# A change to a kernel

A Trainium2 kernel in raw Bass. Each change is traced through the code before it is run; then its result is given, and at the end why.

## The inputs

From the reference program:

~~~python
D_MODEL = 1024
BATCH = 1
SEQ = 1024
DEPTH = 1
DEC_BATCH = 8
DEC_SEQ = 1
PAST_LEN = 2048
PAGE_SIZE = 128
HEAD_DIM = 64
NSA_HEADS = 8
NSA_GROUPS = 2
HPG = NSA_HEADS // NSA_GROUPS
ROT_DIM = HEAD_DIM // 4
ROPE_THETA = 500000.0
CMP_BLK = 32
CMP_STRIDE = 16
CMP_HID = HEAD_DIM
SLC_BLK = 64
N_SEL = 16
WINDOW = 512
Q_BLK = 128
HG_HEADS = 4
HG_FDIM = 128
HG_IDIM = 128
HG_CHUNK = 64
D_FF = 2816
CONV_W = 3
EPS = 1e-6
NEG = -1e30
NSA_WIDTH = NSA_HEADS * HEAD_DIM
KV_WIDTH = NSA_GROUPS * HEAD_DIM
HG_FWIDTH = HG_HEADS * HG_FDIM
HG_IWIDTH = HG_HEADS * HG_IDIM
IN_SPLITS = (NSA_WIDTH, KV_WIDTH, KV_WIDTH, KV_WIDTH, KV_WIDTH, KV_WIDTH, KV_WIDTH, 3 * NSA_HEADS,
             HG_FWIDTH, HG_FWIDTH, HG_IWIDTH, HG_IWIDTH, D_MODEL, D_MODEL)
N_IN = sum(IN_SPLITS)
kernel_name = 'nsa_hgrn2_gated_hybrid_step'
~~~

The reference program's inputs, by name, type and shape:

~~~text
x_prompt: float32 [1, 1024, 1024]
x_sample: float32 [8, 1, 1024]
cache_cmp_k: float32 [1, 160, 128, 2, 64]
cache_cmp_v: float32 [1, 160, 128, 2, 64]
cache_slc_k: float32 [1, 160, 128, 2, 64]
cache_slc_v: float32 [1, 160, 128, 2, 64]
cache_win_k: float32 [1, 8, 512, 2, 64]
cache_win_v: float32 [1, 8, 512, 2, 64]
state_hgrn: float32 [1, 8, 4, 128, 128]
state_ffn_conv: float32 [1, 8, 2, 2816]
page_table: int32 [8, 16]
c_prompt: float32 [1, 1024]
c_sample: float32 [8, 1024]
ada_w: float32 [1, 1024, 6144]
ada_b: float32 [1, 6144]
norm_attn: float32 [1, 1024]
norm_ffn: float32 [1, 1024]
w_in: float32 [1, 1024, 5400]
q_gain: float32 [1, 64]
k_gain: float32 [1, 3, 64]
cmp_w1: float32 [1, 2, 2048, 64]
cmp_w2: float32 [1, 2, 64, 64]
cmp_pe: float32 [1, 2, 32, 64]
hg_lb: float32 [2, 512]
hg_norm: float32 [1, 128]
w_br_nsa: float32 [1, 512, 1024]
w_br_hg: float32 [1, 512, 1024]
w_out: float32 [1, 1024, 1024]
w_up: float32 [1, 1024, 5632]
conv_w: float32 [1, 3, 2816]
conv_b: float32 [1, 2816]
w_down: float32 [1, 2816, 1024]
~~~

## The kernel

This version passes the check below. Parts that the changes do not touch are left out, as marked.

~~~python
import math
import numpy as np
import concourse.bass as bass
import concourse.mybir as mybir
F32 = mybir.dt.float32
F32R = mybir.dt.float32r
BF16 = mybir.dt.bfloat16
I32 = mybir.dt.int32
U32 = mybir.dt.uint32
U8 = mybir.dt.uint8
ALU = mybir.AluOpType
ACT = mybir.ActivationFunctionType
AX = mybir.AxisListType
P = 128
D = 1024
KT = D // P
SEQ = 1024
NB = 8
TOK = SEQ + NB
TT = SEQ // P
CH = TOK // 3
HD = 64
NH = 8
NG = 2
HPG = NH // NG
CMP_STRIDE = 16
NSUB_P = SEQ // CMP_STRIDE
# ... lines 28 to 31 left out
PAGE = 128
PAGES = PAST // PAGE
SUB_PER_PAGE = PAGE // CMP_STRIDE
# ... lines 35 to 37 left out
WIN = 512
# ... lines 39 to 42 left out
X3 = 4128
# ... lines 44 to 50 left out
class Unit:
    def __init__(self, kind, t, h, lo, n, last):
        self.kind, self.t, self.h, self.lo, self.n, self.last = kind, t, h, lo, n, last
def rows_of(t):
    return P if t < TT else NB
class Chain:
    def __init__(self, sem):
        self.sem, self.base, self.n, self.per = sem, 0, 0, None
    def link(self, eng, ins):
        self.n += 1
        ins.then_inc(self.sem, 1)
        eng.wait_ge(self.sem, self.base + self.n)
    def enter(self, i, per):
        self.before = self.base + self.n
# ... lines 65 to 68 left out
def constants():
    q = np.arange(P)[:, None]
    k = np.arange(P)[None, :]
    add = np.zeros((P, 2, P), np.float32)
# ... lines 73 to 89 left out
    for n in range(7):
        m = 64 >> n
        late = [t for t in range(P) if t % (2 * m) >= m]
# ... lines 93 to 107 left out
def allocate(nc):
# ... lines 109 to 123 left out
    s.ring, s.ring_short = region("ring", 8192)
    s.work, s.work_short = region("work", 25904)
# ... lines 126 to 128 left out
    s.add = sb("add", [P, 2, P], BF16)
# ... lines 130 to 138 left out
    s.gidx = sb("gidx", [P, NB], U32)
    s.psall = nc.alloc_psum_tensor("psall", [P, 8 * 512], F32)
    s.ps = [s.psall[:, 512 * i:512 * (i + 1)] for i in range(8)]
    s.stage_sems = []
    def sem(name):
        s.stage_sems.append(nc.alloc_semaphore(name))
        return s.stage_sems[-1]
    s.sem = sem
    s.dve_chain = Chain(nc.alloc_semaphore("dve_chain"))
# ... lines 148 to 152 left out
    s.ksT = view(s.work, 12384, TOK)
    s.kwT = view(s.work, 13416, TOK)
    s.vkv = view(s.work, 14448, TT + 1, 2, P)
# ... lines 156 to 160 left out
def wait(eng, sem, value):
    if not isinstance(value, int) or value > 0:
        eng.wait_ge(sem, value)
# ... lines 164 to 167 left out
def view(t, start, *shape):
    n = 1
    for x in shape:
        n *= x
    v = t[:, start:start + n]
    if len(shape) == 1:
        return v
    names = "abcdef"[:len(shape)]
    return v.rearrange(f"p ({' '.join(names)}) -> p {' '.join(names)}", **dict(zip(names, shape)))
def bc(ap, shape):
    return ap.to_broadcast(list(shape))
def high(eng, hi, src):
    return eng.tensor_copy(hi, src)
def low(eng, lo, src, hi):
# ... lines 182 to 186 left out
class Norm:
    def __init__(self, s, name, A, shift, t, lo, sq, logs, rstd, part, banks):
        self.s, self.A, self.shift, self.t, self.lo = s, A, shift, t, lo
        self.sq, self.logs, self.rstd, self.part, self.banks = sq, logs, rstd, part, banks
        self.squared, self.summed, self.rstd_ready = (s.sem(f"{name}_{x}") for x in ("squared", "summed", "rstd"))
        self.scaled, self.hi_ready, self.ready = (s.sem(f"{name}_{x}") for x in ("scaled", "hi", "ready"))
# ... lines 193 to 216 left out
    def scale_and_take_low(self, v):
        s, ch, t = self.s, self.s.dve_chain, self.t
        dec = slice(SEQ, TOK)
        part = self.part
# ... lines 221 to 237 left out
    rows = view(s.work, 9216, P)
# ... lines 239 to 369 left out
    ch = s.dve_chain
    ch.link(v, v.tensor_scalar(A[:, :, :], s.mod[:, scale:scale + KT, :], 1.0, None, ALU.add))
    ch.link(v, v.tensor_tensor(A[:, :, :], A[:, :, :], bc(s.vec[:, gain:gain + KT].unsqueeze(2), (P, KT, 9)), ALU.mult))
class TokenMajorWeights:
    def __init__(self, s, T):
        self.groups = ((C_Q, 512), (C_KC, 384), (C_VS, 408), (C_HI, 512))
        home, short = (s.work, s.ring), (s.work_short, s.ring_short)
        self.raw = [view(home[g % 2], 4096, KT, w) for g, (_, w) in enumerate(self.groups)]
        self.hi, self.lo = ([short[g % 2](at, KT, w) for g, (_, w) in enumerate(self.groups)] for at in (0, 4096))
        self.loaded = [s.sem(f"t_w{i}") for i in range(4)]
        self.cut, self.split = s.sem("t_cut"), s.sem("t_split")
        self.w_in = T["w_in"][0].rearrange("(k p) n -> p k n", p=P)
    def load(self, eng, g):
        c, w = self.groups[g]
        eng.dma_start(self.raw[g], self.w_in[:, :, c:c + w]).then_inc(self.loaded[g], 16)
    def take_high(self, v, g):
        v.wait_ge(self.loaded[g], 16)
        high(v, self.hi[g], self.raw[g]).then_inc(self.cut, 1)
# ... lines 388 to 394 stand in the diff
    F = 21576
    sq = [view(s.work, F + 512 * i, 512) for i in range(2)]
# ... lines 397 to 399 left out
    NT = TT + 1
    UNITS = 4 * NT
    n_psum = 3
    mm, act_free, dve_free = s.sem("t_mm"), s.sem("t_act_free"), s.sem("t_dve_free")
    squared, summed, rstd_ready = s.sem("t_squared"), s.sem("t_summed"), s.sem("t_rstd")
    normed, turned, turn_read = s.sem("t_normed"), s.sem("t_turned"), s.sem("t_turn_read")
    copied = s.sem("t_copied")
    sent = [s.sem(f"t_sent{i}") for i in range(3)]
    sent_v = s.sem("t_sent_v")
    with nc.Block() as block:
        @block.gpsimd
        def _(pool):
            weights.take_low(pool, 1)
            for g in (2, 3):
# ... lines 414 to 419 stand in the diff
            for u in range(NT, 3 * NT):
                g, t = u // NT, u % NT
                n = rows_of(t)
                st = qn[u % 3]
                sp.wait_ge(normed, u + 1)
                sp.wait_ge(copied, u + 1)
                rows = slice(t * P, t * P + P)
                flat = lambda a: a.rearrange("t g d -> t (g d)")
                if g == 1:
                    for j, (pr, sa) in enumerate(((T["p_ck"], T["s_ck"]), (T["p_cv"], T["s_cv"]), (T["p_sk"], T["s_sk"]))):
                        dst = flat(pr[0, 0, rows]) if t < TT else flat(sa[0, :, 0])
                        sp.dma_start(dst, st[0:n, j * P:(j + 1) * P]).then_inc(sent[u % 3], 16)
                else:
                    dst = flat(T["p_sv"][0, 0, rows]) if t < TT else flat(T["s_sv"][0, :, 0])
                    sp.dma_start(dst, s.vkv[0:n, t, 0, :]).then_inc(sent_v, 16)
                    if t >= TT - WIN // P:
                        rows = slice((t - TT + WIN // P) * P, (t - TT + WIN // P + 1) * P)
                        dst = flat(T["p_wk"][0, 0, rows]) if t < TT else flat(T["s_wk"][0, :, WIN - 1])
# ... lines 438 to 443 stand in the diff
            sp.wait_ge(sent_v, 16 * (NT + WIN // P + 1 + 2))
            for b in range(3):
                sp.wait_ge(sent[b], 16 * sum((3 if u < 2 * NT else u % NT >= TT - WIN // P)
                                             for u in range(NT, 3 * NT) if u % 3 == b))
        @block.tensor
        def _(pe):
            def turn(u):
                g, t = u // NT, u % NT
# ... lines 452 to 454 left out
                pe.wait_ge(normed, u + 1)
                if u >= 2:
                    pe.wait_ge(turn_read, u - 1)
# ... lines 458 to 462 left out
                else:
                    at = 256 if g == 1 else 0
                    last = pe.transpose(out[:, 0:n], qn[u % 3][0:n, at:at + P], s.ident[0:n, 0:n])
                last.then_inc(turned, 1)
            for u in range(UNITS):
# ... lines 468 to 490 left out
                last.then_inc(mm, 1)
                turn(u - 2)
        @block.scalar
        def _(act):
            ch = s.act_chain
            act.preload_act_table_set("natural_log_exp_and_others")
            def evacuate(u):
# ... lines 498 to 501 left out
                if g == 0:
                    src = view(s.ps[6 + u % 2], 0, HPG, P)[:, :, 0:n]
                    act.activation(s.qT[:, :, cols], src, ACT.Copy).then_inc(turn_read, 1)
                else:
                    dst = s.ksT if g == 1 else s.kwT
                    act.activation(dst[:, cols], s.ps[6 + u % 2][:, 0:n], ACT.Copy).then_inc(turn_read, 1)
            norm.take_high(act)
            for u in range(UNITS):
                g, t = u // NT, u % NT
                n = rows_of(t)
                ps = s.ps[u % n_psum]
                act.wait_ge(mm, u + 1)
                if g == 3:
                    ch.link(act, act.activation(s.vhi[0:n, t, :], ps[0:n, :], ACT.Copy))
                    act.nop().then_inc(act_free, 1)
# ... lines 517 to 522 stand in the diff
                if g == 0:
                    act.activation(sq[u % 2][0:n, :], ps[0:n, :], ACT.Square).then_inc(squared, 1)
                elif g == 1:
                    if u >= NT + 3:
                        act.wait_ge(sent[u % 3], 16 * 3 * ((u - NT) // 3))
                    act.activation(qn[u % 3][0:n, P:2 * P], ps[0:n, P:2 * P], ACT.Copy)
                    act.activation(sq[u % 2][0:n, 0:384], ps[0:n, 0:384], ACT.Square).then_inc(squared, 1)
                else:
                    act.activation(s.vkv[0:n, t, :, :], ps[0:n, 0:512].rearrange("p (a c) -> p a c", a=2)[:, :, 0:P],
# ... lines 532 to 536 left out
                act.nop().then_inc(copied, 1)
# ... lines 538 to 545 left out
        def _(v):
# ... lines 547 to 553 left out
            for u in range(3 * NT):
# ... lines 555 to 560 left out
                if g == 0:
                    kinds, heads, gain, out = NG, HPG, 0, qn[u % 3]
                elif g == 1:
                    kinds, heads, gain, out = 2, NG, 1, qn[u % 3]
                else:
                    kinds, heads, gain, out = 1, NG, 3, qn[u % 3]
# ... lines 567 to 579 left out
                if g >= 1 and u >= NT + 3:
                    done = sum((3 if w < 2 * NT else w % NT >= TT - WIN // P)
                               for w in range(NT, u - 2) if w % 3 == u % 3)
                    v.wait_ge(sent[u % 3], 16 * done)
# ... lines 584 to 589 left out
                for kd in range(kinds):
                    x = dst[:, kd, :, 0:16]
                    a, b = (r[0:n, kd * 128:kd * 128 + heads * 16].rearrange("p (h c) -> p h c", c=16) for r in rot)
                    v.tensor_tensor(a, x, bc(s.rope[0:n, t, 0:16].unsqueeze(1), (n, heads, 16)), ALU.mult)
                    ch.link(v, v.tensor_tensor(b, x, bc(s.rope[0:n, t, 16:32].unsqueeze(1), (n, heads, 16)), ALU.mult))
                    v.tensor_tensor(x[:, :, 0:8], a[:, :, 0:8], b[:, :, 8:16], ALU.subtract)
                    ch.link(v, v.tensor_tensor(x[:, :, 8:16], a[:, :, 8:16], b[:, :, 0:8], ALU.add))
                if g == 2:
                    ga = s.gates[0:n, t, :]
                    ch.link(v, v.tensor_scalar(ga, ga, 1.0, None, ALU.add))
                    ch.link(v, v.reciprocal(ga, ga))
# ... lines 601 to 623 stand in the diff
    pe_terms, pe_read = s.sem("c_pe_terms"), s.sem("c_pe_read")
    def pipeline(eng, first, second, third):
        first(0, 0, NSUB_P)
        first(0, 1, NSUB_P)
        second(0, 0, NSUB_P)
        first(1, 0, NSUB_S)
        second(0, 1, NSUB_P)
        third(0, 0, NSUB_P)
# ... lines 632 to 643 left out
        third(NB, 1, NSUB_S)
    def nothing(q, a, n):
        pass
# ... lines 647 to 668 stand in the diff
                    pool.indirect_dma_start(
                        out=rows[a].rearrange("p t c -> p (t c)"), out_offset=None,
                        in_=src[0].rearrange("n (j t) g d -> (n j) (t g d)", t=CMP_STRIDE),
# ... lines 672 to 680 stand in the diff
                        last = pe.matmul(s.ps[7][0:HD, a:a + 1], w1[:, a, e, r * HD:(r + 1) * HD],
# ... lines 682 to 687 stand in the diff
                    wait(pe, evac_a if bank % 2 else evac_v, 2 * (2 * q + a - 1) + bank // 2 + 1)
                    for j in range(4):
                        last = pe.transpose(s.ps[bank][:, j * P:j * P + n], rows[a][0:n, 4 * bank + j, :],
                                            s.ident[0:n, 0:n])
                    last.then_inc(turned, 1)
            def mix(q, a, n):
                pe.wait_ge(evac_a, 2 * (2 * q + a) + 2)
                pe.wait_ge(evac_v, 2 * (2 * q + a) + 2)
                wait(pe, summed, 2 * q + a - 1)
# ... lines 697 to 700 left out
            def make(q, a, n):
                m = n - 1
                pe.wait_ge(gelu, 2 * q + a + 1)
                wait(pe, placed, 2 * q + a - 1)
# ... lines 705 to 713 left out
        def evacuate(eng, copy, done, banks):
            def run(q, a, n):
                wait(eng, mixed, 2 * q + a - 1)
                for bank in banks:
                    eng.wait_ge(turned, 4 * (2 * q + a) + bank + 1)
                    src = view(s.ps[bank], 0, 2, 2, P)
# ... lines 720 to 726 left out
        def _(act):
            act.wait_ge(pe_terms, 1)
            def lift_gelu(q, a, n):
                m = n - 1
                act.wait_ge(mixed, 2 * q + a + 1)
                wait(act, summed, 2 * q + a - 1)
                src = view(s.ps[4 + a], 0, NG, P)
                act.activation(lifted[a][0:HD, :, 0:m], src[HD:P, :, 1:n], ACT.Identity,
                               bias=pe_h[0:HD, a:a + 1]).then_inc(lift, 1)
                act.wait_ge(summed, 2 * q + a + 1)
# ... lines 737 to 754 stand in the diff
                wait(v, gelu, 2 * q + a - 1)
                src = view(s.ps[4 + a], 0, NG, P)
                v.tensor_tensor(hid[a][0:HD, :, 0:m], src[0:HD, :, 0:m], lifted[a][0:HD, :, 0:m],
                                ALU.add).then_inc(summed, 1)
            def place(q, a, n):
                m = n - 1
                v.wait_ge(made, 2 * q + a + 1)
                if a == 0:
                    keys = s.kcT.rearrange("p q n -> p (q n)")
                    for g in range(NG):
                        half = slice(g * HD, (g + 1) * HD)
                        last = v.tensor_copy(keys[half, bass.ds(q * P, m)], s.ps[6][half, g * P:g * P + m])
                else:
                    values = s.vc.rearrange("p q n -> p (q n)")
# ... lines 769 to 803 stand in the diff
    cmp_masked, cmp_inverted, cmp_normed = s.sem("a_cmp_masked"), s.sem("a_cmp_inverted"), s.sem("a_cmp_normed")
    turned, high_done, low_done, pv = s.sem("a_turned"), s.sem("a_high"), s.sem("a_low"), s.sem("a_pv")
    o_half, o_done, o_moved = s.sem("a_o_half"), s.sem("a_o_done"), [s.sem(f"a_o_moved_{e}") for e in "pav"]
    units, tiles, items = [], [], []
    at = 0
    for t in range(TT):
        for g in range(NG):
            for kind in (1, 2):
# ... lines 812 to 821 left out
                at = 0 if at + size > PROB else at
# ... lines 823 to 852 left out
    def probability(u, j):
        return prob[:, u.at + j * u.n * P:u.at + (j + 1) * u.n * P]
    with nc.Block() as block:
        @block.sync
        def _(sp):
            sp.dma_start(cmp_add_f, T["c_cmp_add"]).then_inc(masks_in, 16)
# ... lines 859 to 867 stand in the diff
                if p >= 2:
                    pool.wait_ge(scored, pair_items[p - 2] + 1)
                pool.tensor_copy(buf[0][half], s.qT[half, :, cols]).then_inc(q_high_p, 1)
                pool.wait_ge(q_high_p, p + 1)
                pool.tensor_tensor(buf[1][half], s.qT[half, :, cols], buf[0][half], ALU.subtract).then_inc(q_low_p, 1)
                pool.wait_ge(q_low_p, p + 1)
            def normalise(i):
                kind, u, j = items[i]
                if kind == "cmp":
# ... lines 877 to 880 left out
                    pool.tensor_tensor(cmp_prob, cmp_prob, bc(cmp_total.unsqueeze(2), (P, NH, HD)),
                                       ALU.mult).then_inc(cmp_normed, 1)
                    return
                column = (u.g * HPG + j) * 3 + u.kind
                pool.wait_ge(inverted, heads_before[i] + 1)
                p = probability(u, j)
                pool.tensor_scalar(p, p, recip[:, u.index % 4, j:j + 1], s.gates[:, u.t, column:column + 1],
# ... lines 888 to 899 stand in the diff
            heads = cmps = 0
            for what, i in plan:
                if what == "queries":
                    pool.wait_ge(v_low, 2)
                    wait(pool, normed, heads)
                    wait(pool, cmp_normed, cmps)
# ... lines 906 to 915 left out
        def _(pe):
            def scores(i):
                kind, u, j = items[i]
                wait(pe, exped, i - 1)
                ps, cols = score[i % 2], slice(u.t * P, (u.t + 1) * P)
                if kind == "cmp":
                    for g in range(NG):
                        pe.matmul(ps[:, 512 * g:512 * g + 256], s.identb[:, :],
                                  bc(cmp_add[:, u.t, :].unsqueeze(1), (P, HPG, HD)), start=True, stop=False)
                    for h in range(HPG):
                        for g in range(NG):
                            last = pe.matmul(ps[:, 512 * g + h * HD:512 * g + h * HD + NC_P],
                                             s.qT[g * HD:(g + 1) * HD, h, cols],
                                             s.kcT[g * HD:(g + 1) * HD, 0, 0:NC_P], start=False, stop=(h == HPG - 1))
                    last.then_inc(scored, 1)
                    return
                pe.wait_ge(q_low_p, u.pair + 1)
                pe.wait_ge(q_low_v, u.pair + 1)
                keys = (kx if u.g else ka)[u.kind - 1]
                q_hi, q_lo = (part[:, j, :] for part in q_split[u.pair % 2])
                begin = place(u)
                for c0, c1 in ((0, u.n),) if u.n <= 4 else ((0, (u.n + 1) // 2), ((u.n + 1) // 2, u.n)):
                    diag, far = c1 == u.n, u.kind == 2 and u.t >= WIN // P and c0 == 0
# ... lines 939 to 948 left out
            def turn(i):
                u, c = tiles[i]
                if i == u.first:
                    pe.wait_ge(normed, HPG * (u.index + 1))
                wait(pe, low_done, i - 1)
# ... lines 954 to 992 left out
        def _(act):
            def queries(p):
# ... lines 995 to 998 left out
                act.activation(buf[0][other], s.qT[half, :, cols], ACT.Copy).then_inc(q_high_a, 1)
            def exponent(i):
# ... lines 1001 to 1006 left out
                wait(act, turned, u.freed)
                if u.index >= 4:
                    act.wait_ge(inverted, HPG * (u.index - 4) + j + 1)
                begin = place(u)
                act.activation(probability(u, j), score[i % 2][:, begin:begin + u.n * P], ACT.Exp, bias=top[:, i % 4:i % 4 + 1],
                               accum_out=total[:, u.index % 4, j:j + 1]).then_inc(exped, 1)
            def high_part(i):
# ... lines 1014 to 1016 left out
                wait(act, pv, i - 2)
                act.activation(split_T[i % 3][0][0:rows], turn_ps[i % 2][0:rows, :], ACT.Copy).then_inc(high_done, 1)
            def lower_half(p):
                act.wait_ge(pv, pair_last[p] + 1)
                wait(act, o_done, p)
                act.activation(o_low[0:HD], out_ps[p % 2][HD:P, :], ACT.Copy).then_inc(o_half, 1)
            queries(0)
# ... lines 1024 to 1039 stand in the diff
            for what, i in plan:
                if what == "queries":
                    queries(i)
# ... lines 1043 to 1046 left out
                elif what == "tile":
                    while waiting and items[waiting[0]][1].index <= tiles[i][0].index:
# ... lines 1049 to 1056 left out
            act.activation(s.oN[:, 2, 0:SEQ], s.qT[:, 2, 0:SEQ], ACT.Copy).then_inc(o_moved[1], 1)
            act.wait_ge(o_moved[1], 1)
        @block.vector
        def _(v):
            ch = s.dve_chain
            def queries(p):
# ... lines 1063 to 1067 left out
                v.tensor_tensor(buf[1][other], s.qT[half, :, cols], buf[0][half], ALU.subtract).then_inc(q_low_v, 1)
            def maximum(i):
# ... lines 1070 to 1080 left out
                heads = score[i % 2].rearrange("p (g j n) -> p g j n", g=NG, n=HD)[:, :, 0:HPG]
                most = cmp_top.rearrange("p (g j) -> p g j", g=NG)
                ch.link(v, v.tensor_reduce(most, heads, AX.X, ALU.max))
                v.tensor_tensor(cmp_prob.rearrange("p (g j) n -> p g j n", g=NG), heads,
                                bc(most.unsqueeze(3), (P, NG, HPG, HD)), ALU.subtract).then_inc(maxed, 1)
            def invert(i):
                kind, u, j = items[i]
                if kind == "head":
                    v.wait_ge(exped, i + 1)
                    if u.index >= 4:
                        v.wait_ge(normed, HPG * (u.index - 4) + j + 1)
                    v.reciprocal(recip[:, u.index % 4, j:j + 1], total[:, u.index % 4, j:j + 1]).then_inc(inverted, 1)
                    return
                v.wait_ge(cmp_masked, u.t + 1)
                wait(v, cmp_normed, u.t)
# ... lines 1096 to 1099 left out
                v.tensor_tensor(cmp_total, cmp_total, gate, ALU.mult).then_inc(cmp_inverted, 1)
            def low_part(i):
# ... lines 1102 to 1105 left out
                v.tensor_tensor(lo, turn_ps[i % 2][0:rows, :], hi, ALU.subtract).then_inc(low_done, 1)
            def gather(p):
                g, cols = p % 2, slice(p // 2 * P, (p // 2 + 1) * P)
# ... lines 1109 to 1122 stand in the diff
            v.tensor_copy(cmp_add, cmp_add_f).then_inc(mask_cast, 1)
            v.wait_ge(vc_high, 1)
            v.tensor_tensor(vc_short[0:NC_P, :, 0, :], s.vc[0:NC_P, 0, :].rearrange("p (g d) -> p g d", g=NG),
                            vc_short[0:NC_P, :, 1, :], ALU.subtract).then_inc(vc_split, 1)
            waiting = []
            for what, i in plan:
# ... lines 1129 to 1133 left out
                elif what == "tile":
                    mine = [w for w in waiting if items[w][1].index <= tiles[i][0].index]
# ... lines 1136 to 1148 left out
def stage_decode_attention(nc, s, T, next_weights):
# ... lines 1150 to 1160 left out
    rows = view(s.work, X3, 2048)[0:ROWS]
# ... lines 1162 to 1181 left out
    small, q_ready = s.sem("d_small"), s.sem("d_q_ready")
# ... lines 1183 to 1192 left out
    def source(i):
# ... lines 1194 to 1196 left out
    with nc.Block() as block:
# ... lines 1198 to 1232 left out
        def _(pe):
# ... lines 1234 to 1240 left out
            def turn(i):
                b = batch(i)
                src, first, _ = source(i)
# ... lines 1244 to 1348 left out
        def _(v):
# ... lines 1350 to 1435 left out
            for g in range(NG):
                half = slice(g * HD, (g + 1) * HD)
                src = s.qT[half, :, SEQ:TOK].rearrange("p j b -> p b j")
# ... lines 1439 to 1473 left out
class ForgetWeights:
    def __init__(self, s, T):
        self.raw = view(s.work, 9288, KT, P)
        self.hi, self.lo = s.work_short(8256, KT, P), s.work_short(9288, KT, P)
        self.loaded, self.cut, self.split = s.sem("h_loaded"), s.sem("h_cut"), s.sem("h_split")
        self.w_in = T["w_in"][0].rearrange("(k p) n -> p k n", p=P)
# ... lines 1480 to 1487 left out
def stage_hgrn(nc, s, T, first_weights, next_weights):
    kinds = (C_HF, C_HQ, C_HG)
    w_in = T["w_in"][0].rearrange("(k p) n -> p k n", p=P)
    raw = [view(s.ring, 2048 * i + 1024, KT, P) for i in range(2)]
# ... lines 1492 to 1496 left out
    S = view(s.ring, 7168, TT, P)
# ... lines 1498 to 1505 left out
    od, sqd, lnd, rstd_d, part = (st[:, 64 + 8 * i:72 + 8 * i] for i in range(5))
# ... lines 1507 to 1529 left out
    def late(x, m):
# ... lines 1531 to 1533 left out
    with nc.Block() as block:
# ... lines 1535 to 1550 left out
        def _(pool):
# ... lines 1552 to 1559 left out
            def centre(h, u):
# ... lines 1561 to 1579 left out
                else:
                    pool.wait_ge(oh_done, h + 1)
                    pairs = bp.rearrange("p (b m) -> p b m", m=2)
# ... lines 1583 to 1935 left out
    def __init__(self, s, T):
        self.raw = [view(t, at + 2048, 2, KT, P) for t, at in ((s.ring, 0), (s.work, 16512))]
        self.hi, self.lo = ([short(at + o, 2, KT, P) for short, at in ((s.ring_short, 0), (s.work_short, 16512))]
                            for o in (0, 2048))
        self.w_br = [view(t, at + 4096, 2, 4, P) for t, at in ((s.ring, 0), (s.work, 16512))]
        self.loaded = [s.sem(f"x_loaded{i}") for i in range(2)]
        self.cut, self.split = s.sem("x_cut"), s.sem("x_split")
        self.w_in = T["w_in"][0].rearrange("(k p) n -> p k n", p=P)
        self.nsa = T["w_br_nsa"][0].rearrange("(g j d) n -> g d j n", g=NG, d=HD)
        self.hg = T["w_br_hg"][0].rearrange("(h p) n -> p h n", p=P)
    def load_branches(self, sp, n, h):
        col = n * P
        for dst, src in ((self.w_br[h][0:HD, 0], self.nsa[0, :, :, bass.ds(col, P)]),
                         (self.w_br[h][HD:P, 0], self.nsa[1, :, :, bass.ds(col, P)]),
                         (self.w_br[h][:, 1], self.hg[:, :, bass.ds(col, P)])):
# ... lines 1951 to 1960 left out
def stage_mix(nc, s, T, gate_weights):
    ada = T["ada_w"].rearrange("(k p) n -> p k n", p=P)
    raw, w_hi, w_lo, loaded = gate_weights.raw, gate_weights.hi, gate_weights.lo, gate_weights.loaded
# ... lines 1964 to 1966 left out
    part = view(s.work, 23696, TOK)
# ... lines 1968 to 1972 left out
    with nc.Block() as block:
# ... lines 1974 to 2000 left out
        def _(pe):
# ... lines 2002 to 2007 left out
            with pe.Fori(0, KT // 2) as i:
                for h in range(2):
                    n = 2 * i + h
                    pe.wait_ge(split, n + 1)
                    for kind in range(4):
                        branch = kind // 2
                        for c in range(3):
# ... lines 2015 to 2021 left out
                            else:
                                src = s.oH if branch else s.oN
# ... lines 2024 to 2042 left out
        def _(v):
# ... lines 2044 to 2048 left out
            def body(n, h, i, more):
                for branch in range(2):
                    for c in range(3):
# ... lines 2052 to 2054 left out
                        at = mix[:, bass.ds(n * TOK + c * CH, CH)]
# ... lines 2056 to 2073 left out
def stage_out_projection(nc, s, T, norm):
    w = T["w_out"].rearrange("(k p) n -> p k n", p=P)
    mix, mix_hi, mix_lo = view(s.work, 8256, KT, TOK), s.work_short(16512, KT, TOK), s.work_short(8256, KT, TOK)
    raw = [view(s.ring, 2048 * i + 1024, KT, P) for i in range(2)]
    w_hi, w_lo = ([s.ring_short(2048 * i + at, KT, P) for i in range(2)] for at in (0, 1024))
    part = view(s.ring, 4096, NB)
# ... lines 2080 to 2084 left out
    with nc.Block() as block:
# ... lines 2086 to 2137 left out
        def _(v):
# ... lines 2139 to 2149 left out
            for n in range(KT):
                for c in range(3):
# ... lines 2152 to 2154 left out
                    at = s.xT[:, n, c * CH:c * CH + m]
# ... lines 2156 to 2164 left out
class UpWeights:
    def __init__(self, s, T):
        self.raw = [view(s.ring, 4096 * f + 2048, 2, KT, P) for f in range(2)]
        self.split = [[s.ring_short(4096 * f + 2048 * i, 2, KT, P) for i in range(2)] for f in range(2)]
        self.rows = view(s.work, 19208, DFF)
        self.loaded, self.rows_in = [s.sem(f"f_up_in{i}") for i in range(2)], s.sem("f_rows_in")
        self.w_up = T["w_up"].rearrange("(k p) n -> p k n", p=P)
        self.state = T["state_ffn_conv"]
    def load(self, sp, f, h):
        for part in range(2):
# ... lines 2175 to 2179 left out
def stage_ffn(nc, s, T, up_weights, norm):
# ... lines 2181 to 2190 left out
    rows = up_weights.rows
# ... lines 2192 to 2199 left out
    buf_out, turned, copied, out = s.sem("f_buf_out"), s.sem("f_turned"), s.sem("f_copied"), s.sem("f_out")
# ... lines 2201 to 2213 left out
    with nc.Block() as block:
# ... lines 2215 to 2260 left out
        def _(pe):
# ... lines 2262 to 2268 left out
            def body(g, par, up, down):
# ... lines 2270 to 2293 left out
                if down:
                    weights = wd if up else wd_last
# ... lines 2296 to 2343 left out
        def _(v):
# ... lines 2345 to 2386 left out
            def body(g, par, up, down, more=True):
# ... lines 2388 to 2403 left out
                if down:
                    for n in range(KT):
                        for c in range(3):
# ... lines 2407 to 2411 left out
                            at = x[:, n, c * CH:c * CH + m]
# ... lines 2413 to 2432 left out
def stage_output(nc, s, T):
    y = [view(s.ring, 1024 * i, D) for i in range(2)]
    turned, done = s.sem("o_turned"), [s.sem("o_done_v"), s.sem("o_done_a")]
    sent = [s.sem(f"o_sent{i}") for i in range(2)]
    with nc.Block() as block:
        @block.tensor
        def _(pe):
            for t in range(TT + 1):
                n = rows_of(t)
                for half in range(2):
                    g = 2 * t + half
                    wait(pe, done[half], t - 3)
# ... lines 2445 to 2448 left out
        def copy_half(eng, copy, half):
            for t in range(TT + 1):
                n = rows_of(t)
                eng.wait_ge(turned, 2 * t + half + 1)
                wait(eng, sent[t % 2], 16 * (t // 2))
# ... lines 2454 to 2461 left out
        def _(sp):
            for t in range(TT + 1):
# ... lines 2464 to 2466 left out
                sp.dma_start(dst, y[t % 2][0:rows_of(t), :]).then_inc(sent[t % 2], 16)
            for b in range(2):
                sp.wait_ge(sent[b], 16 * len(range(b, TT + 1, 2)))
def program(nc, T):
    s = allocate(nc)
    projections = TokenMajorWeights(s, T)
# ... lines 2473 to 2481 stand in the diff
    gate_weights = GateWeights(s, T)
    stage_hgrn(nc, s, T, forget_weights, gate_weights)
    stage_mix(nc, s, T, gate_weights)
    norm = Norm(s, "n2", s.A2, SH2, view(s.work, 0, KT, TOK), s.work_short(0, KT, TOK),
                [view(s.ring, 4104 + 1032 * i, TOK) for i in range(2)], view(s.ring, 6168, TOK),
                view(s.work, 24768, TOK), view(s.work, 25800, KT, NB), (5, 6, 7))
    stage_out_projection(nc, s, T, norm)
    stage_ffn(nc, s, T, UpWeights(s, T), norm)
# ... lines 2490 to 2501 left out
def kernel(**inputs):
# ... lines 2503 to 2505 left out
    arrays, T = {}, {}
# ... lines 2507 to 2510 left out
        T[name] = nc.dram_tensor(f"in_{name}", a.shape, mybir.dt.from_np(a.dtype), kind="ExternalInput").ap()
    for name, shape in _OUTS:
        T[name] = nc.dram_tensor(f"out_{name}", shape, F32, kind="ExternalOutput").ap()
# ... lines 2514 to 2516 left out
    pages = np.ascontiguousarray(np.repeat(inputs["page_table"].T, SUB_PER_PAGE, axis=0))
    arrays["in_page_rows"] = pages
    T["page_rows"] = nc.dram_tensor("in_page_rows", pages.shape, I32, kind="ExternalInput").ap()
# ... lines 2520 to 2523 left out
~~~

## The check

Each version is built for the chip and then run in the instruction-level simulator with its race detector on. The run must end, and the outputs must be finite and agree with the reference within bounds. A version can fail by a data race, a semaphore race, a deadlock, NaN or inf, wrong values, a read of memory that it has not written, or a refusal by the build. The simulator fills memory that was never written with NaN and refuses most reads of bytes that still belong to an earlier tile.

## Change 1, to the kernel above

~~~diff
--- before.py
+++ after.py
@@ -388,7 +388,76 @@
     def take_low(self, pool, g):
         pool.wait_ge(self.cut, g + 1)
         low(pool, self.lo[g], self.raw[g], self.hi[g]).then_inc(self.split, 1)
-def stage_token_major(nc, s, T, weights, norm):
+class Splits:
+    def __init__(self, s):
+        self.s = s
+        self.kx = [s.ring_short(7168, SEQ), s.work_short(24880, SEQ)]
+        self.ka = [s.work_short(12384, SEQ), s.work_short(13416, SEQ)]
+        self.rounded = [s.ring_short(6144, SEQ), s.work_short(6176, SEQ)]
+        self.raw = [s.ksT, s.kwT]
+        self.values = [s.work_short(at, TT // 2, 2, NG, 2, HD) for at in (X3, 14448)]
+        self.late = view(s.work, 7200, TT // 2, 2, P)
+        self.source = (s.vkv[:, 0:TT // 2], self.late)
+        self.k_round, self.k_low_x, self.k_low_a, self.k_high = (s.sem(f"k_{n}") for n in ("round", "low_x", "low_a", "high"))
+        self.v_copied, self.v_high, self.v_low = (s.sem(f"v_{n}") for n in ("copied", "high", "low"))
+    def round_keys(self, pool, kind):
+        pool.tensor_copy(self.kx[kind][HD:P, :], self.raw[kind][HD:P, 0:SEQ]).then_inc(self.k_round, 1)
+        pool.tensor_copy(self.rounded[kind][0:HD, :], self.raw[kind][0:HD, 0:SEQ]).then_inc(self.k_round, 1)
+    def lower_keys(self, v, kind, turn):
+        v.wait_ge(self.k_round, 2 * turn + 1)
+        v.tensor_tensor(self.kx[kind][0:HD, :], self.raw[kind][HD:P, 0:SEQ], self.kx[kind][HD:P, :],
+                        ALU.subtract).then_inc(self.k_low_x, 1)
+        v.wait_ge(self.k_round, 2 * turn + 2)
+        v.wait_ge(self.k_low_x, turn + 1)
+        v.tensor_tensor(self.ka[kind][HD:P, :], self.raw[kind][0:HD, 0:SEQ], self.rounded[kind][0:HD, :],
+                        ALU.subtract).then_inc(self.k_low_a, 1)
+    def place_keys(self, act, kind, turn):
+        act.wait_ge(self.k_low_a, turn + 1)
+        act.activation(self.ka[kind][0:HD, :], self.rounded[kind][0:HD, :], ACT.Copy).then_inc(self.k_high, 1)
+    def packed(self, part):
+        heads = self.source[part].rearrange("p c k (g d) -> p (c k) g d", g=NG)
+        return heads, self.values[part].rearrange("p c k g x d -> p (c k) g x d")
+    def keep_late(self, act):
+        act.activation(self.late, self.s.vkv[:, TT // 2:TT], ACT.Copy).then_inc(self.v_copied, 1)
+    def high_values(self, act, part):
+        act.wait_ge(self.v_copied, 1)
+        wait(act, self.v_low, part)
+        heads, packed = self.packed(part)
+        act.activation(packed[:, :, :, 1, :], heads, ACT.Copy).then_inc(self.v_high, 1)
+    def low_values(self, pool, part):
+        pool.wait_ge(self.v_high, part + 1)
+        heads, packed = self.packed(part)
+        pool.tensor_tensor(packed[:, :, :, 0, :], heads, packed[:, :, :, 1, :], ALU.subtract).then_inc(self.v_low, 1)
+class CompressInputs:
+    def __init__(self, s, T):
+        self.s, self.T = s, T
+        self.rows = [view(s.work, 2048 * a, CMP_STRIDE, P) for a in range(2)]
+        self.w1 = view(s.work, 6176, 2, 8, 2 * HD)
+        self.pe_rows = view(s.work, 22472, P)
+        self.pages, self.pages_f, self.sub = view(s.work, 24776, NB), view(s.work, 24784, NB), view(s.work, 24792, 1)
+        self.prompt_in = [s.sem(f"c_prompt{a}") for a in range(2)]
+        self.paged, self.small, self.weights_in, self.idx_ready = (s.sem(f"c_{n}") for n in ("paged", "small", "w1", "idx"))
+    def load_small(self, sp):
+        sp.dma_start(self.sub, self.T["c_sub"]).then_inc(self.paged, 16)
+        sp.dma_start(self.pages.bitcast(I32), self.T["page_rows"]).then_inc(self.paged, 16)
+        sp.dma_start(self.pe_rows[0:32, :], self.T["cmp_pe"][0].rearrange("a (r q) d -> (a r) (q d)", q=2)).then_inc(self.small, 16)
+    def load_rows(self, sp, a):
+        src = (self.T["p_ck"], self.T["p_cv"])[a]
+        sp.dma_start(self.rows[a][0:NSUB_P].rearrange("p t c -> p (t c)"),
+                     src[0, 0].rearrange("(n t) g d -> n (t g d)", t=CMP_STRIDE)).then_inc(self.prompt_in[a], 16)
+    def load_weights(self, sp):
+        for a in range(2):
+            for r in range(2):
+                sp.dma_start(self.w1[:, a, :, r * HD:(r + 1) * HD],
+                             self.T["cmp_w1"][0, a, r * 1024:(r + 1) * 1024].rearrange("(e q) h -> q e h", q=P)
+                             ).then_inc(self.weights_in, 16)
+    def index(self, v):
+        ch = self.s.dve_chain
+        v.wait_ge(self.paged, 32)
+        ch.link(v, v.tensor_copy(self.pages_f, self.pages.bitcast(I32)))
+        ch.link(v, v.tensor_scalar(self.pages_f, self.pages_f, float(SUB_PER_PAGE), self.sub[:, 0:1], ALU.mult, ALU.add))
+        v.tensor_copy(self.s.gidx[:, :], self.pages_f).then_inc(self.idx_ready, 1)
+def stage_token_major(nc, s, T, weights, norm, splits, inputs):
     groups, raw, w_hi, w_lo, w_loaded = weights.groups, weights.raw, weights.hi, weights.lo, weights.loaded
     cut, split = weights.cut, weights.split
     w_in = T["w_in"][0].rearrange("(k p) n -> p k n", p=P)
@@ -414,6 +483,11 @@
                 pool.wait_ge(mm, (g - 1) * NT)
                 weights.load(pool, g)
                 weights.take_low(pool, g)
+            pool.wait_ge(mm, 3 * NT)
+            pool.wait_ge(turn_read, 3 * NT)
+            splits.round_keys(pool, 1)
+            for part in range(2):
+                splits.low_values(pool, part)
         @block.sync
         def _(sp):
             weights.load(sp, 1)
@@ -438,6 +512,16 @@
                         sp.dma_start(dst, st[0:n, 0:P]).then_inc(sent[u % 3], 16)
                         dst = flat(T["p_wv"][0, 0, rows]) if t < TT else flat(T["s_wv"][0, :, WIN - 1])
                         sp.dma_start(dst, s.vkv[0:n, t, 1, :]).then_inc(sent_v, 16)
+            sp.wait_ge(mm, 3 * NT)
+            sp.wait_ge(normed, 3 * NT)
+            inputs.load_small(sp)
+            for b in range(3):
+                sp.wait_ge(sent[b], 16 * 9)
+            for a in range(2):
+                inputs.load_rows(sp, a)
+            sp.wait_ge(splits.k_high, 1)
+            sp.wait_ge(splits.v_low, 2)
+            inputs.load_weights(sp)
             sp.wait_ge(copied, UNITS)
             sp.dma_start(T["hi_rows"], s.vhi[0:NB, TT, :]).then_inc(sent_v, 16)
             sp.dma_start(T["gate_rows"], s.gates[0:NB, TT, :]).then_inc(sent_v, 16)
@@ -517,6 +601,16 @@
                     act.nop().then_inc(copied, 1)
                     if u <= 3 * NT + 1:
                         evacuate(u - 2)
+                    if u == 3 * NT + 2:
+                        act.wait_ge(mm, 3 * NT)
+                        splits.place_keys(act, 1, 0)
+                    if u == 3 * NT + 3:
+                        act.wait_ge(copied, 3 * NT)
+                        splits.keep_late(act)
+                        splits.high_values(act, 0)
+                    if u == 3 * NT + 5:
+                        act.wait_ge(sent_v, 16 * (NT + WIN // P + 1))
+                        splits.high_values(act, 1)
                     continue
                 if u >= 2:
                     act.wait_ge(summed, u - 1)
@@ -601,23 +695,20 @@
                 v.nop().then_inc(normed, 1)
             for u in range(3 * NT, UNITS):
                 v.nop().then_inc(dve_free, 1)
-def stage_compress(nc, s, T):
-    rows = [view(s.ring, 2048 * a, CMP_STRIDE, P) for a in range(2)]
-    pairs = [view(s.ring, 4096 + 2048 * a, NG, 8, P) for a in range(2)]
-    w1 = view(s.work, X3 + 1888, 2, 8, 2 * HD)
-    w2 = view(s.work, 24392, 3, HD)
-    pe_rows = view(s.work, X3 + 128, P)
-    peT = view(s.work, X3 + 256, 2, 2, 8)
-    pe_h = view(s.work, X3 + 288, 2)
-    lifted = [view(s.work, X3 + 320 + 256 * a, NG, P) for a in range(2)]
-    hid = [view(s.work, X3 + 832 + 256 * a, NG, P) for a in range(2)]
-    act_h = [view(s.work, X3 + 1344 + 256 * a, NG, P) for a in range(2)]
-    pages = view(s.work, X3 + 1856, NB)
-    pages_f = view(s.work, X3 + 1864, NB)
-    sub = view(s.work, X3 + 1872, 1)
-    small, idx_ready = s.sem("c_small"), s.sem("c_idx")
+            splits.lower_keys(v, 1, 0)
+            inputs.index(v)
+def stage_compress(nc, s, T, splits, inputs):
+    R = 4096
+    rows, w1, pe_rows, prompt_in = inputs.rows, inputs.w1, inputs.pe_rows, inputs.prompt_in
+    pairs = [view(s.ring, 2048 * a, NG, 8, P) for a in range(2)]
+    peT = view(s.ring, R, 2, 2, 8)
+    pe_h = view(s.ring, R + 32, 2)
+    lifted = [view(s.ring, R + 64 + 256 * a, NG, P) for a in range(2)]
+    hid = [view(s.ring, R + 576 + 256 * a, NG, P) for a in range(2)]
+    act_h = [view(s.ring, R + 1088 + 256 * a, NG, P) for a in range(2)]
+    w2 = view(s.ring, R + 1600, 3, HD)
+    w2_in = s.sem("c_w2")
     rows_in = [s.sem(f"c_rows{a}") for a in range(2)]
-    prompt_in = [s.sem(f"c_prompt{a}") for a in range(2)]
     turned, mixed, made = s.sem("c_turned"), s.sem("c_mixed"), s.sem("c_made")
     evac_a, evac_v = s.sem("c_evac_a"), s.sem("c_evac_v")
     lift, summed, gelu, placed = s.sem("c_lift"), s.sem("c_summed"), s.sem("c_gelu"), s.sem("c_placed")
@@ -647,22 +738,12 @@
     with nc.Block() as block:
         @block.sync
         def _(sp):
-            for a in range(2):
-                for r in range(2):
-                    sp.dma_start(w1[:, a, :, r * HD:(r + 1) * HD],
-                                 T["cmp_w1"][0, a, r * 1024:(r + 1) * 1024].rearrange("(e q) h -> q e h", q=P)
-                                 ).then_inc(small, 16)
-                sp.dma_start(w2[0:HD, a, :], T["cmp_w2"][0, 0]).then_inc(small, 16)
-            sp.dma_start(pe_rows[0:32, :], T["cmp_pe"][0].rearrange("a (r q) d -> (a r) (q d)", q=2)).then_inc(small, 16)
-            sp.dma_start(w2[0:HD, 2, :], T["cmp_w2"][0, 1]).then_inc(small, 16)
-            sp.dma_start(sub, T["c_sub"]).then_inc(small, 16)
-            sp.dma_start(pages.bitcast(I32), T["page_rows"]).then_inc(small, 16)
-            for a, src in enumerate((T["p_ck"], T["p_cv"])):
-                sp.dma_start(rows[a][0:NSUB_P].rearrange("p t c -> p (t c)"),
-                             src[0, 0].rearrange("(n t) g d -> n (t g d)", t=CMP_STRIDE)).then_inc(prompt_in[a], 16)
+            for i in range(3):
+                sp.dma_start(w2[0:HD, i, :], T["cmp_w2"][0, i // 2]).then_inc(w2_in, 16)
         @block.gpsimd
         def _(pool):
-            pool.wait_ge(idx_ready, 1)
+            splits.round_keys(pool, 0)
+            pool.wait_ge(inputs.idx_ready, 1)
             for b in range(NB):
                 for a, src in enumerate((T["cache_cmp_k"], T["cache_cmp_v"])):
                     pool.wait_ge(turned, 4 * (2 * b + a) + 4)
@@ -672,9 +753,10 @@
                         in_offset=bass.IndirectOffsetOnAxis(ap=s.gidx[:, b:b + 1], axis=0)).then_inc(rows_in[a], 16)
         @block.tensor
         def _(pe):
-            pe.wait_ge(small, 160)
+            pe.wait_ge(inputs.small, 16)
             pe.transpose(s.ps[6][:, 0:32], pe_rows[0:32, :], s.ident[0:32, 0:32]).then_inc(pe_terms, 1)
             pe.wait_ge(pe_read, 1)
+            pe.wait_ge(inputs.weights_in, 64)
             for a in range(2):
                 for r in range(2):
                     for e in range(8):
@@ -682,6 +764,7 @@
                                          peT[:, a, r, e:e + 1], start=(r + e == 0), stop=(r * e == 7))
             last.then_inc(pe_terms, 1)
             pe.wait_ge(pe_read, 2)
+            pe.wait_ge(w2_in, 48)
             def turn(q, a, n):
                 pe.wait_ge(*((prompt_in[a], 16) if isinstance(q, int) and q == 0 else (rows_in[a], 16 * q)))
                 for bank in range(4):
@@ -737,18 +820,16 @@
                 wait(act, made, 2 * q + a - 1)
                 act.activation(act_h[a][0:HD, :, 0:m], hid[a][0:HD, :, 0:m], ACT.Gelu_apprx_tanh).then_inc(gelu, 1)
             act.wait_ge(pe_read, 2)
+            splits.place_keys(act, 0, 1)
             pipeline(act, evacuate(act, lambda o, i: act.activation(o, i, ACT.Copy), evac_a, (1, 3)), lift_gelu, nothing)
         @block.vector
         def _(v):
             ch = s.dve_chain
-            v.wait_ge(small, 160)
-            ch.link(v, v.tensor_copy(pages_f, pages.bitcast(I32)))
-            ch.link(v, v.tensor_scalar(pages_f, pages_f, float(SUB_PER_PAGE), sub[:, 0:1], ALU.mult, ALU.add))
-            v.tensor_copy(s.gidx[:, :], pages_f).then_inc(idx_ready, 1)
             v.wait_ge(pe_terms, 1)
-            v.tensor_copy(view(s.work, X3 + 256, 32), s.ps[6][:, 0:32]).then_inc(pe_read, 1)
+            v.tensor_copy(view(s.ring, R, 32), s.ps[6][:, 0:32]).then_inc(pe_read, 1)
             v.wait_ge(pe_terms, 2)
             v.tensor_copy(pe_h[0:HD, :], s.ps[7][0:HD, 0:2]).then_inc(pe_read, 1)
+            splits.lower_keys(v, 0, 1)
             def add(q, a, n):
                 m = n - 1
                 v.wait_ge(lift, 2 * q + a + 1)
@@ -769,35 +850,28 @@
                     last = v.tensor_copy(values[0:m, bass.ds(q * P, P)], s.ps[7][0:m, 0:P])
                 last.then_inc(placed, 1)
             pipeline(v, evacuate(v, v.tensor_copy, evac_v, (0, 2)), add, place)
-def stage_prompt_attention(nc, s, T):
+def stage_prompt_attention(nc, s, T, splits):
     PROB = 6656
     prob = view(s.ring, 0, PROB)
     cmp_prob = view(s.ring, PROB, NH, HD)
-    kx = [s.ring_short(PROB + 512, SEQ), s.work_short(24136, SEQ)]
-    ka = [s.work_short(12384, SEQ), s.work_short(13416, SEQ)]
-    k_raw = [s.ksT, s.kwT]
+    kx, ka, values, v_low, k_high = splits.kx, splits.ka, splits.values, splits.v_low, splits.k_high
     split_T = [[s.work_short(1024 * i + 512 * part, 512) for part in range(2)] for i in range(3)]
     cmp_mul = view(s.work, 3072, TT, HD)
     o_low = view(s.work, 3584, 512)
     HALF = TT // 2
-    values = [s.work_short(at, HALF, 2, NG, 2, HD) for at in (X3, 14448)]
-    v_late = view(s.work, 0, HALF, 2, P)
     q_split = [[s.work_short(6176 + 1024 * i + 512 * part, HPG, P) for part in range(2)] for i in range(2)]
     cmp_add = view(s.work, 23880, 256).bitcast(BF16).rearrange("p (t n) -> p t n", t=TT)
     cmp_add_f = view(s.ring, 0, TT, HD)
-    vc_short = s.work_short(25160, NG, 2, HD)
-    top = view(s.work, 25416, 4)
-    total = view(s.work, 25420, 4, HPG)
-    recip = view(s.work, 25436, 4, HPG)
-    cmp_top = view(s.work, 25452, NH)
-    cmp_total = view(s.work, 25460, NH)
-    k_rounded = s.ring_short(2048, 2, SEQ)
+    vc_short = s.work_short(24136, NG, 2, HD)
+    top = view(s.work, 24392, 4)
+    total = view(s.work, 24396, 4, HPG)
+    recip = view(s.work, 24412, 4, HPG)
+    cmp_top = view(s.work, 24428, NH)
+    cmp_total = view(s.work, 24436, NH)
     score = [s.psall[:, 1024 * i:1024 * (i + 1)] for i in range(2)]
     turn_ps = [s.ps[4], s.ps[5]]
     out_ps = [s.ps[6], s.ps[7]]
     masks_in, mask_cast, window_out = s.sem("a_masks"), s.sem("a_mask_cast"), s.sem("a_window_out")
-    v_high, v_low, v_copied, k_round, k_low_x, k_low_a, k_high = (
-        s.sem(f"a_{n}") for n in ("v_high", "v_low", "v_copied", "k_round", "k_low_x", "k_low_a", "k_high"))
     vc_high, vc_split = s.sem("a_vc_high"), s.sem("a_vc_split")
     q_high_p, q_high_a, q_low_p, q_low_v = (s.sem(f"a_{n}") for n in ("q_high_p", "q_high_a", "q_low_p", "q_low_v"))
     scored, maxed, exped, inverted, normed = (s.sem(f"a_{n}") for n in ("scored", "maxed", "exped", "inverted", "normed"))
@@ -859,9 +933,6 @@
             sp.dma_start(cmp_mul, T["c_cmp_mul"]).then_inc(masks_in, 16)
         @block.gpsimd
         def _(pool):
-            for kind in range(2):
-                pool.tensor_copy(kx[kind][HD:P, :], k_raw[kind][HD:P, 0:SEQ]).then_inc(k_round, 1)
-                pool.tensor_copy(k_rounded[0:HD, kind, :], k_raw[kind][0:HD, 0:SEQ]).then_inc(k_round, 1)
             def queries(p):
                 g, cols, buf = p % 2, slice(p // 2 * P, (p // 2 + 1) * P), q_split[p % 2]
                 half = slice(g * HD, (g + 1) * HD)
@@ -888,12 +959,6 @@
                                    ALU.mult, ALU.mult).then_inc(normed, 1)
             queries(0)
             queries(1)
-            pool.wait_ge(k_round, 4)
-            for part, raw in enumerate((s.vkv[:, 0:HALF], v_late)):
-                pool.wait_ge(v_high, part + 1)
-                heads = raw.rearrange("p c k (g d) -> p (c k) g d", g=NG)
-                packed = values[part].rearrange("p c k g x d -> p (c k) g x d")
-                pool.tensor_tensor(packed[:, :, :, 0, :], heads, packed[:, :, :, 1, :], ALU.subtract).then_inc(v_low, 1)
             for new, old in ((T["s_wk"], T["cache_win_k"]), (T["s_wv"], T["cache_win_v"])):
                 pool.dma_start(new[0, :, 0:WIN - 1].rearrange("b t g d -> b (t g d)"),
                                old[0, :, 1:WIN].rearrange("b t g d -> b (t g d)")).then_inc(window_out, 16)
@@ -1024,16 +1089,6 @@
             queries(1)
             act.activation(vc_short[0:NC_P, :, 1, :], s.vc[0:NC_P, 0, :].rearrange("p (g d) -> p g d", g=NG),
                            ACT.Copy).then_inc(vc_high, 1)
-            for kind in range(2):
-                act.wait_ge(k_low_a, kind + 1)
-                act.activation(ka[kind][0:HD, :], k_rounded[0:HD, kind, :], ACT.Copy).then_inc(k_high, 1)
-            act.activation(v_late, s.vkv[:, HALF:TT], ACT.Copy).then_inc(v_copied, 1)
-            for part, raw in enumerate((s.vkv[:, 0:HALF], v_late)):
-                act.wait_ge(v_copied, 1)
-                wait(act, v_low, part)
-                heads = raw.rearrange("p c k (g d) -> p (c k) g d", g=NG)
-                packed = values[part].rearrange("p c k g x d -> p (c k) g x d")
-                act.activation(packed[:, :, :, 1, :], heads, ACT.Copy).then_inc(v_high, 1)
             act.wait_ge(mask_cast, 1)
             act.wait_ge(v_low, 2)
             waiting = []
@@ -1109,14 +1164,6 @@
                 v.wait_ge(o_half, p + 1)
                 v.tensor_tensor(s.qT[g * HD:(g + 1) * HD, :, cols], view(out_ps[p % 2], 0, HPG, P)[0:HD],
                                 o_low[0:HD].rearrange("p (j n) -> p j n", j=HPG), ALU.add).then_inc(o_done, 1)
-            for kind in range(2):
-                v.wait_ge(k_round, 2 * kind + 1)
-                v.tensor_tensor(kx[kind][0:HD, :], k_raw[kind][HD:P, 0:SEQ], kx[kind][HD:P, :],
-                                ALU.subtract).then_inc(k_low_x, 1)
-                v.wait_ge(k_round, 2 * kind + 2)
-                v.wait_ge(k_low_x, kind + 1)
-                v.tensor_tensor(ka[kind][HD:P, :], k_raw[kind][0:HD, 0:SEQ], k_rounded[0:HD, kind, :],
-                                ALU.subtract).then_inc(k_low_a, 1)
             queries(0)
             queries(1)
             v.wait_ge(masks_in, 32)
@@ -2473,9 +2520,10 @@
     norm = Norm(s, "n1", s.A1, SH1, s.xT, s.xT_r, [view(s.work, 10760 + 1032 * i, TOK) for i in range(2)],
                 view(s.work, 12824, TOK), view(s.work, 13856, TOK), view(s.work, 14888, KT, NB), (1, 6, 7))
     stage_modulation(nc, s, T, norm, projections)
-    stage_token_major(nc, s, T, projections, norm)
-    stage_compress(nc, s, T)
-    stage_prompt_attention(nc, s, T)
+    splits, inputs = Splits(s), CompressInputs(s, T)
+    stage_token_major(nc, s, T, projections, norm, splits, inputs)
+    stage_compress(nc, s, T, splits, inputs)
+    stage_prompt_attention(nc, s, T, splits)
     recycle(nc, s)
     forget_weights = ForgetWeights(s, T)
     stage_decode_attention(nc, s, T, forget_weights)
~~~

### Trace

1. Hunks in order.
 - `Splits`: key and value splits, with semaphores k_round, k_low_x, k_low_a, k_high, v_copied, v_high, v_low. `CompressInputs`: rows, w1, pe_rows, pages, sub, with semaphores prompt_in, paged, small, w1, idx.
 - `stage_token_major`: Pool rounds kind 1 and takes value lows. SP loads compress inputs. ACT places keys and value highs at units 29, 30 and 32. DVE ends with `lower_keys(v, 1, 0)` and `index(v)`.
 - `stage_compress`: scratch moves to the ring from R = 4096, pairs to ring 0, `w2_in` replaces part of `small`, and kind 0 keys are split here as turn 1.
 - `stage_prompt_attention`: the splits leave; vc_short, top, total, recip, cmp_top and cmp_total move.
 - `program`: builds and passes the two objects.

2. Address units. `ring_short(2048 * i + at, KT, P)` with at in (0, 1024) gives 1024 elements per 1024 units, so a short element takes one 4-byte word.
 - Work: rows 0..4096; values[0] 4128..6176; rounded[1] 6176..7200; late 7200..8224; w1 6176..8224; ka[0] 12384..13408 over ksT; ka[1] 13416..14440 over kwT; values[1] 14448..16496 over vkv chunks 0 to 7; pe_rows 22472..22600; pages to sub 24776..24793; kx[1] 24880..25904, exactly the region's end.
 - Ring: pairs 0..4096; compress scratch 4096..5888 (1600 + 192 = 1792); rounded[0] 6144..7168; kx[0] 7168..8192.
 - Both regions fit. The overlaps to order include rounded[1] and late against w1, everything low against the group 2 weights, and values[1] against vkv.

3. Group 2 weights. They lie in work: hi 0..3264, raw and lo 4096..7360 (8 × 408). Group 3 takes the whole ring, 0..8192. Does any new write hit group 2 weights still being read? Pool has `pool.wait_ge(mm, 3 * NT)` = 27, SP has `sp.wait_ge(mm, 3 * NT)`, and ACT in group 3 has passed `act.wait_ge(mm, u + 1)` with at least 28. The mm increment rides on the last matmul, and the Trainium skill's TensorE page states that matmuls complete in program order. Closed. Kind 0 uses the ring, and only in the next stage.

4. Kind 1 keys. The source kwT is written by ACT's `evacuate`; the last, unit 26, runs at u = 28. Pool waits turn_read 27 before `round_keys(pool, 1)`.
 - k_round goes 1, 2. DVE waits 1, writes kx[1][0:64], then waits k_round 2 and k_low_x 1 before ka[1][64:128] overwrites the old kwT half. Its readers, the Pool copy and DVE's own subtraction, are both finished.
 - ACT waits k_low_a 1 and overwrites ka[1][0:64], whose readers are done too. Columns 1024..1032 of kwT are not touched.
 - Both SBUF inputs of each DVE subtraction start at the same partition, 64 or 0, so the two-quadrant hazard does not arise.

5. Can ACT blocking at u = 29 form a cycle? It waits for DVE's `lower_keys`, which follows 27 normalisations and bare nops. DVE waits for Pool, whose waits are mm 27 and turn_read 27, both earlier than ACT's unit 29. PE may stall on act_free meanwhile, but nothing in that chain needs later matmuls. No cycle.

6. Values. At u = 30 ACT waits copied 27 and copies vkv[4:8] to late, then high_values(0) waits v_copied 1 and writes values[0]. Pool takes low 0, giving v_low 1.
 - At u = 32 ACT waits sent_v ≥ 16·(9+4+1) = 224. Group 2 issues 9 DMAs to p_sv or s_sv and 5 to p_wv or s_wv (t = 4..8): 14·16 = 224, the full count.
 - Can the later hi_rows and gate_rows increments fill that wait? They come after `sp.wait_ge(copied, UNITS)`, which needs ACT past u = 35. No.
 - high_values(1) then overwrites vkv chunks 0 to 7. Their readers: the DMAs (sent_v), Pool's low 0 (`wait(act, self.v_low, part)` with 1) and, through v_high, ACT's high_values(0), and ACT's own copy to late (v_copied). Chunk 8 survives for decode.

7. SP. After the loop it waits mm 27 and normed 27, then loads pe_rows, sub and pages. pe_rows covers the last 128 words of sq[1] (22088..22600), read before normed 27. The scratch declared on the left-out lines near sq cannot be placed against 24776 and 24880; what DVE normalises with is finished by then, but whether qn reaches there is not shown.

8. Does `sp.wait_ge(sent[b], 16 * 9)` admit wrong increments? Group 1 units 9..17 give three units per b, three DMAs each: 9. Group 2 also increments sent[u % 3], from u = 22. DVE at u = 22 waits done over w < 20 with w % 3 = 1: units 10, 13, 16 give 9 and unit 19 gives 0, so 144. normed 23 follows that wait and SP issues unit 22's DMA after it. Units 23 and 24 work likewise for b = 2 and 0. All group 1 DMAs therefore finish before another one increments the same semaphore, and 144 is unambiguous. The p_ck and p_cv bytes in DRAM have landed before `load_rows` reads them.

9. w1 over rounded[1] and late: SP waits k_high 1, after ACT's read and, through k_low_a, DVE's read of rounded[1]; and v_low 2, after Pool's and, through v_high, ACT's read of late. SP issued load_small before these waits, so DVE's paged 32 (two DMAs) can be met; v_low 2 depends only on DMAs already issued. No cycle with hi_rows either.

10. Compress counts. small 16 is one DMA; weights_in 64 is four; w2_in 48 is three, with i // 2 = 0, 0, 1 matching the old three loads. prompt_in 16 was incremented in the earlier block and nothing else increments it before use. PE waits on each before the operand is read. gidx is written before idx_ready, on which Pool waits.

11. Kind 0, turn 1: DVE waits k_round 3 and 4 and k_low_x 2; ACT waits k_low_a 2. DVE reaches this after both pe_read increments, as does ACT, and Pool's rounding has no wait. No cycle. Compress scratch ends at ring 5888, below rounded[0] at 6144. PE reads pe_rows before the first transposed row, so later key writes on those columns follow it through made.

12. prob 0..6656 and cmp_prob 6656..7168 leave kx[0] alone, of the split buffers reusing only rounded[0], already consumed. vc_short 24136..24392, top 24392 and cmp_total ending 24444 stay below kx[1] at 24880. In compress the printed buffers miss values, ka and kx[1]. The left-out PE waits there can use k_high and v_low, both at 2 already; whether they name another removed semaphore is not shown.

13. Weighing. No printed access lacks an order, and no wait lacks its increments. The riskiest new access is high_values(1) writing over vkv while output DMAs and Pool read it; `act.wait_ge(sent_v, 16 * (NT + WIN // P + 1))` and the v_low wait close it. What remains is the unseen scratch near 24776..25904. The forecast is a pass.

Verdict before the run: it passes the check (chance of passing: 82 in 100).

### Result

The version failed with a data race.

~~~text
RaceCondition: Serialization hazard (Pool instruction with Q7 core 0 reading SBUF partitions 64-79 then Pool instruction with Q7 core 4 reading SBUF partitions 64-79): the earlier instruction is Pool instruction #16 and engine Pool is only synchronized with Pool instructions through #15 when the current instruction issues; two Q7 cores both reading, or both writing, the same 16 SBUF partitions at the same time can corrupt data and hang the Pool engine (seen on trn2 hardware). Make the Pool engine wait for the earlier instruction's completion before it issues the current one.
Earlier instruction:
I-2792 :  PL TensorCopy out=[dt.float32r@ring_short_7168_1024_474_set+65536:[[1024, 64], [1, 1024]]] in=[dt.float32@work_set+1670240:[[25904, 64], [1, 1024]]]  update:S[k_round]++1
Current instruction:
I-2798 :  PL DMACopy out=[dt.float32@work_set:[[25904, 128], [1, 2048]]] in=[dt.float32@in_cache_cmp_k_set:[[2048, 1280], [1, 2048]], dt.uint32@gidx_set:[[8, 128], [1, 1]], R[Pool_last_index_2796]] queue=qPoolDynamic mode=Copy oob_is_err=True cce_op=AluOpType.bypass single_packet=False ant_dge_precooked=False  update:S[c_rows0]+=16
~~~

## Trying a fix

The message names two Pool instructions in `stage_compress`. I-2792, Pool instruction #16, is the first copy of `splits.round_keys(pool, 0)`: it starts at partition 64, so Q7 core 0 reads partitions 64-79. I-2798 is the indirect DMA; `gidx` spans 128 partitions, so core 4 reads 64-79. Between them stands only `pool.wait_ge(inputs.idx_ready, 1)`, set on DVE in the previous stage, which proves nothing about this copy. The change put the rounding there. A repair must make Pool wait for its own copies: kind 1 brings `k_round` to 2, kind 0 to 4, so a wait for 4 covers both. It belongs before the loop. Kind 1 needs none: `low_values` waits `v_high`, which ACT raises after `place_keys`, hence after `k_round` 2. In attention each `queries` call ends by waiting `q_low_p`.

~~~diff
--- before.py
+++ after.py
@@ -744,4 +744,5 @@
         def _(pool):
             splits.round_keys(pool, 0)
+            pool.wait_ge(splits.k_round, 4)
             pool.wait_ge(inputs.idx_ready, 1)
             for b in range(NB):
~~~

The wait for `k_round` 4 needs all four increments, so both kind 0 copies have completed before any indirect DMA issues. The copies wait for nothing, so no deadlock arises, and DVE's waits for 3 and 4 keep their counts. No space changes. The remaining risk is a second fault in the left-out compress or attention lines, above all around the moved buffers and key splits; the printed accesses there appear ordered, so a pass is likely. Chance of passing: 85 in 100.

The patched version failed with a data race.

~~~text
RaceCondition: Single-core race (core 0)
READ(work_short_6176_512_3461) without proper synchronization with prior op WRITE(work_short_6176_512_3461) which is Activation instruction #373, but this READ is only synchronized with Activation instructions through #372.
Prior Instruction I-6299 : ACT Activation out=[dt.float32r@work_short_6176_512_3461_set+32768:[[512, 64], [1, 512]]] in=[dt.float32@work_set+8256:[[25904, 64], [1032, 4], [1, 128]], 0, 1, 0] func=ActivationFunctionType.Copy  update:S[a_q_high_a]++1
Current Instruction I-3893 :  PE Matmult wait:S[a_q_low_v]>=1 out=[dt.float32@psall_set:[[4096, 128], [1, 128]]] in=[dt.float32r@work_short_12384_1024_476_set:[[1024, 128], [1, 128]], dt.float32r@work_short_6176_512_3461_set:[[512, 128], [1, 128]]] start_tensor_calc=True stop_tensor_calc=False tile_size=(128, 128) tile_position=(0, 0) 
~~~

### A second try, on top of the first

The first try closed its fault: that message is gone, and a second fault it hid now shows, in `stage_prompt_attention`. I-6299 is ACT's `queries(0)`, instruction #373: it writes `buf[0][other]`, partitions 64-127 of `work_short_6176_512_3461`, and raises `a_q_high_a`. I-3893, a PE matmul over all 128 partitions, reads them knowing ACT only through #372. `scores` waits `q_low_p` and `q_low_v`, Pool's and DVE's work, never `q_high_a`. Before the change ACT ran `queries(0)`, `queries(1)`, then raised `k_high`; a left-out PE wait on it likely covered both. Now `k_high` is already 2 when the stage begins. The repair must give PE ACT's increment for its own pair. `scores` is the place: pair 1 is covered by the same line, and later pairs no longer lean on `exped`.

~~~diff
--- before.py
+++ after.py
@@ -998,4 +998,5 @@
                 pe.wait_ge(q_low_p, u.pair + 1)
                 pe.wait_ge(q_low_v, u.pair + 1)
+                pe.wait_ge(q_high_a, u.pair + 1)
                 keys = (kx if u.g else ka)[u.kind - 1]
                 q_hi, q_lo = (part[:, j, :] for part in q_split[u.pair % 2])
~~~

Each ACT `queries` call raises `q_high_a` once, so `u.pair + 1` counts exactly the pair being read, as for the two waits beside it. ACT runs pairs 0 and 1 before its plan, and the later ones at the same plan entries as Pool and DVE, so a deadlock is unlikely. No space moves. What remains is another order that the removed splits supplied to a left-out line; none appears in print. Chance of passing: 85 in 100.

The patched version passed the check.

The pass confirms both waits together: `k_round` 4 for Pool, `q_high_a` for PE (not run on a chip). They cure the faults and keep the change; the second wait was tested only on top of the first. The gathers can no longer overlap the kind 0 rounding. The first try's "Between them stands only" is false: `pool.wait_ge(turned, 4 * (2 * b + a) + 4)` stands there too. The role of `exped` for later pairs rests on left-out lines.

## Why change 1 failed

Two rules decide the case. By the message, two Q7 cores both reading, or both writing, the same 16 partitions can corrupt data and hang the Pool engine (seen on trn2), so Pool must wait for its own earlier instruction; the Trainium skill's GPSIMD page agrees that consecutive Pool instructions are no barrier. Before the change, no rounding copy preceded the gathers in that block. The `turned` wait does not help: its first value, 4, needs only the prompt rows, `pe_rows`, the weights and the `pe_read` values that PE waits for, none of which depends on kind 0's copies.

The second rule: a reader needs an order after every writer of its operand. The two low parts say nothing of ACT's copy into `buf[0][other]`. ACT's `k_high` and `v_high` copies used to follow its first two `queries` calls, and the move took that order away. The PE wait that carried the order to the matmul stands on left-out lines, so that link is inferred.

On a chip. By the message, a run on the chip could corrupt data or hang the Pool engine (not run).

The trace in hindsight. Step 11 missed the first fault. It noted "Pool's rounding has no wait" and closed it with "No cycle", testing the missing wait only for deadlock. Step 10 checked only the data order: "gidx is written before idx_ready, on which Pool waits". Neither asked whether the rounding copies had completed before Pool's next instruction.

The diff showed the answer: `round_keys` has a Pool operand at `[HD:P]`, and the gathers take a full-height operand with no k_round wait between them. The removed line `pool.wait_ge(k_round, 4)`, in the attention stage, kept such a wait before the value subtractions there. Step 1 did not list it.

Step 4 applied a start-partition rule to DVE only. For kind 1 the missing check happens to close through `k_low_a` and `v_high`.

Step 12 missed the second fault. It found k_high and v_low "both at 2 already" and took that as safe, but a wait met before the stage begins no longer orders PE after the ACT query copies that used to precede those increments. The printed lines of `scores` wait for Pool's and DVE's low parts and not for `q_high_a`, which the patched version adds.

Step 13's "No printed access lacks an order" is false by the first fault; the matmul of the second stands on left-out lines.

To carry over. When a change moves Pool instructions next to others whose operands start at different partitions, count the Q7 cores from each start and look for a Pool wait on the earlier instruction's completion, even when both only read. List every completion wait the moved block leaves behind, and for each increment that now comes earlier, ask which instructions used to be ordered by it.
